# A change to a kernel

A Trainium2 kernel in raw Bass. Each change is traced through the code before it is run; then its result is given, and at the end why.

## The inputs

From the reference program:

~~~python
D_MODEL = 2048
BATCH = 1
SEQ = 256
DEPTH = 1
M_HEADS = 4
M_HEAD_DIM = 256
M_WIDTH = M_HEADS * M_HEAD_DIM
M_CHUNK = 64
M_CONV = 4
A_HEADS = 8
A_HEAD_DIM = 128
A_WIDTH = A_HEADS * A_HEAD_DIM
MOBA_BLOCK = 256
MOBA_TOPK = 3
Q_CHUNK = 16
REL_BUCKETS = 32
REL_MAX_DIST = 128
N_GROUPS = 4
EXP_PER_GROUP = 8
N_EXPERTS = N_GROUPS * EXP_PER_GROUP
TOP_K_IN_GROUP = 2
D_FF_EXPERT = 256
N_BRANCH = 2
RMS_EPS = 1e-6
LN_EPS = 1e-5
IN_COLS = 4 * M_WIDTH + 2 * M_HEADS + 3 * A_WIDTH + N_BRANCH * D_MODEL
kernel_name = 'hybrid_mlstm_moba_hmoe'
_drawn_inputs = setup_inputs
def setup_inputs(seed: int = 0) -> dict:
    key = jax.random.key(seed)
    ks = jax.random.split(key, 20)
    f32 = jnp.float32
    def nrm(k, shape, scale):
        return jax.random.normal(k, shape, f32) * scale
    i_bias = nrm(ks[4], (DEPTH, M_HEADS), 0.1)
    f_bias = jnp.linspace(3.0, 6.0, M_HEADS, dtype=f32)[None, :] + nrm(ks[5], (DEPTH, M_HEADS), 0.1)
    return {
        'x': nrm(ks[0], (BATCH, SEQ, D_MODEL), 1.0),
        'norm1_g': 1.0 + nrm(ks[1], (DEPTH, D_MODEL), 0.02),
        'w_in': nrm(ks[2], (DEPTH, D_MODEL, IN_COLS), D_MODEL ** -0.5),
        'conv_w': nrm(ks[3], (DEPTH, M_CONV, 2 * M_WIDTH), M_CONV ** -0.5),
        'if_bias': jnp.concatenate([i_bias, f_bias], axis=-1),
        'mnorm_g': 1.0 + nrm(ks[6], (DEPTH, M_WIDTH), 0.02),
        'w_branch_m': nrm(ks[7], (DEPTH, M_WIDTH, D_MODEL), M_WIDTH ** -0.5),
        'w_branch_a': nrm(ks[8], (DEPTH, A_WIDTH, D_MODEL), A_WIDTH ** -0.5),
        'w_out': nrm(ks[9], (DEPTH, D_MODEL, D_MODEL), D_MODEL ** -0.5),
        'rel_bias': nrm(ks[10], (REL_BUCKETS, A_HEADS), 0.5),
        'norm2_g': 1.0 + nrm(ks[11], (DEPTH, D_MODEL), 0.02),
        'w_grp': nrm(ks[12], (DEPTH, D_MODEL, N_GROUPS), D_MODEL ** -0.5),
        'b_grp': nrm(ks[13], (DEPTH, N_GROUPS), 0.01),
        'w_exp': nrm(ks[14], (DEPTH, D_MODEL, N_EXPERTS), D_MODEL ** -0.5),
        'b_exp': nrm(ks[15], (DEPTH, N_EXPERTS), 0.01),
        'w1': nrm(ks[16], (DEPTH, N_EXPERTS, D_MODEL, D_FF_EXPERT), D_MODEL ** -0.5),
        'w3': nrm(ks[17], (DEPTH, N_EXPERTS, D_MODEL, D_FF_EXPERT), D_MODEL ** -0.5),
        'w2': nrm(ks[18], (DEPTH, N_EXPERTS, D_FF_EXPERT, D_MODEL), D_FF_EXPERT ** -0.5),
        'final_g': 1.0 + nrm(ks[19], (D_MODEL,), 0.02),
    }
def setup_inputs(seed=0):
    import zlib
    import numpy as np
    out = dict(_drawn_inputs(seed))
    spreads = {}
    factors = {'mnorm_g': 3.285, 'b_grp': 4.928, 'b_exp': 11.581, 'final_g': 8.509, 'norm2_g': 2.76}
    for name, (base, spread) in spreads.items():
        noise = np.random.default_rng([zlib.crc32(name.encode()), seed]).standard_normal(out[name].shape)
        drawn = base * np.exp(spread * noise) if base else spread * noise
        out[name] = __import__('jax').numpy.asarray(drawn.astype(out[name].dtype))
    for name, factor in factors.items():
        out[name] = (out[name] * factor).astype(out[name].dtype)
    return out
~~~

## The kernel

This version passes the check below. Parts that the changes do not touch are left out, as marked.

~~~python
from contextlib import ExitStack, contextmanager
import numpy as np
import concourse.bass as bass
from concourse import mybir
F32 = mybir.dt.float32
F32R = mybir.dt.float32r
I32 = mybir.dt.int32
ALU = mybir.AluOpType
ACT = mybir.ActivationFunctionType
AX = mybir.AxisListType
ds = bass.ds
P = 128
T = 256
TT = T // P
D = 2048
DC = D // P
# ... lines 17 to 21 left out
BUCKETS, MAX_DIST = 32, 128
GROUPS, PER_GROUP = 4, 8
EXPERTS = GROUPS * PER_GROUP
# ... lines 25 to 33 left out
UNIT = 256
HALF_K = DC // 2
RAW = 4
# ... lines 37 to 43 stand in the diff
UNITS_VO = 2 * M_WIDTH // UNIT
UNITS_VA = A_WIDTH // UNIT
UNITS_GATES = 2 * D // UNIT
# ... lines 47 to 56 left out
SLOTS = 64
PAIRS = 2 * T
CHUNKS = T // SLOTS
GROUPS_OUT = TT * D // 512
N_PAIRS = EXPERTS // 2
# ... lines 62 to 67 left out
def bucket_onehot():
    n = np.arange(T)
    half = BUCKETS // 2
    large = half + (np.log(np.maximum(n, 1).astype(np.float32) / half)
                    / np.log(MAX_DIST / half) * (BUCKETS - half)).astype(np.int32)
    bucket = np.where(n < half, n, np.minimum(large, BUCKETS - 1))
# ... lines 74 to 78 left out
class Steps:
    def __init__(self, eng, sem):
        self.eng, self.sem, self.n, self.loops = eng, sem, 0, []
    def done(self, ins):
        ins.then_inc(self.sem, 1)
        self.n += 1
        value = self.n
        for i, per in self.loops:
            value = i * per + value
        self.eng.wait_ge(self.sem, value)
    @contextmanager
    def loop(self, start, end, per):
        entered = self.n
        with self.eng.Fori(start, end) as i:
            self.n -= start * per
            self.loops.append((i, per))
            yield i
            self.loops.pop()
            assert self.n == entered - start * per + per, (self.n - entered + start * per, per)
        self.n = entered + (end - start) * per
def layer(nc, x, norm1_g, w_in, conv_w, if_bias, mnorm_g, w_branch_m, w_branch_a, w_out, rel_bias,
          norm2_g, w_grp, b_grp, w_exp, b_exp, w1, w3, w2, final_g, onehot, out):
    ctx = ExitStack()
    with ctx:
        place = {"at": 2048, "end": 229 * 1000}
        def sb(name, shape, dt=F32, at=None):
            size = int(np.prod(shape[1:])) * 4
            where = place["at"] if at is None else at
            if at is None:
                place["at"] += (size + 31) // 32 * 32
            assert where + size <= place["end"], (name, where + size)
            return nc.alloc_sbuf_tensor_at(name, shape, dt, offset=where)
        def sem(name):
            return ctx.enter_context(nc.semaphore(name))
        KB = 1024
        AT_TOK = place["at"]
        AT_ACT = AT_TOK + 24 * KB
        AT_WRAW = AT_ACT + 32 * KB
        AT_WSPLIT = AT_WRAW + 32 * KB
        AT_GATES = AT_WSPLIT + 32 * KB
        AT_QK = AT_GATES + 32 * KB
        AT_SMALL = AT_QK + 32 * KB
        place["at"] = AT_SMALL
# ... lines 122 to 130 left out
        xg = sb("xg", [P, DC, PAIRS + SLOTS], at=AT_TOK + 16 * KB)
        w13 = [sb("w13_a", [P, 2, DC, FF], at=AT_GATES), sb("w13_b", [P, 2, DC, FF], at=AT_WRAW)]
        AT_W2 = (place["end"] - 16 * KB) // 32 * 32
        w2s = [[sb("w2_a0", [P, FC, D], at=AT_QK + 16 * KB), sb("w2_b0", [P, FC, D], at=AT_WRAW + 32 * KB)],
               [sb("w2_a1", [P, FC, D], at=AT_W2), sb("w2_b1", [P, FC, D], at=AT_WRAW + 48 * KB)]]
        x2lo = sb("x2lo", [P, TT, D], F32R, at=AT_QK)
        x2hi = sb("x2hi", [P, TT, D], F32R, at=AT_TOK)
        fin = sb("fin", [P, TT, D], at=AT_TOK + 16 * KB)
        fin_g = sb("fin_g", [P, D], at=AT_TOK + 32 * KB)
# ... lines 140 to 145 stand in the diff
        mask_st = sb("mask_st", [P, P])
        params = sb("params", [P, PARAM_ROWS])
        g2T = sb("g2T", [P, DC])
        stat = sb("stat", [P, 64])
        power = sb("power", [P, TT])
        AT_PHASE = place["at"]
# ... lines 152 to 165 left out
        AT_CONV = place["at"]
# ... lines 167 to 173 left out
        AT_EARLY = AT_CONV + 20 * KB
# ... lines 175 to 181 left out
        pre = sb("pre", [P, 2, T + CONV - 1], at=AT_CONV + 8 * KB)
        conv = sb("conv", [P, 2, 2, T], at=AT_CONV + 11 * KB)
        csig = sb("csig", [P, 2, T], at=AT_CONV + 16 * KB)
        diag = sb("diag", [P, TT, P], at=AT_CONV + 18 * KB)
        bsum = sb("bsum", [P, 2, 2, T], at=AT_CONV + 4 * KB)
        osum = sb("osum", [P, TT, UNIT], at=AT_CONV + 8 * KB)
        sqs = sb("sqs", [P, TT, UNIT], at=AT_CONV + 10 * KB)
        x2u = sb("x2u", [P, 2, TT, UNIT], at=AT_CONV + 12 * KB)
        x2T = sb("x2T", [P, 2, 2, T], at=AT_CONV + 16 * KB)
        xsq = sb("xsq", [P, TT, D], at=AT_QK)
        place["at"] = AT_PHASE
        wrt = sb("wrt", [P, DC, 64], at=AT_CONV)
        iota_s = sb("iota_s", [P, PAIRS], at=AT_PHASE)
        fold_r = sb("fold_r", [P, GROUPS + EXPERTS], at=AT_CONV + 6400)
        lgT = sb("lgT", [P, T], at=AT_CONV + 6656)
        place["at"] = AT_PHASE + 2 * KB + 256
        brt = sb("brt", [P, GROUPS + EXPERTS])
        sq2 = sb("sq2", [P, TT, UNITS_OUT])
        lr = sb("lr", [P, TT, GROUPS + EXPERTS])
        iota_e = sb("iota_e", [P, EXPERTS])
        AT_HID = place["at"]
        place["at"] += 2 * KB
        iota_c = sb("iota_c", [P, CHUNKS, SLOTS])
# ... lines 205 to 211 stand in the diff
        rank = sb("rank", [P, TT, EXPERTS])
        AT_ONES_R = place["at"]
# ... lines 214 to 228 stand in the diff
        place["at"] = AT_SEL + 4 * KB
        sg = sb("sg", [P, FC * P])
        mix = sb("mix", [P, TT, P])
        spare = sb("spare", [P, 1])
# ... lines 233 to 238 stand in the diff
        hidT = sb("hidT", [P, FC, P], at=AT_HID)
        hid = sb("hid", [P, FC * P], at=AT_HID + KB)
        ps = ctx.enter_context(nc.psum_tensor("ps", [P, 8, 512], F32))
# ... lines 242 to 247 left out
        dve_s, pool_s = sem("dve_step"), sem("pool_step")
# ... lines 249 to 257 left out
 sem(n) for n in ("if_products", "if_copied", "if_summed", "absf_ready", "expf_ready", "onef_ready", "lnf_ready",
# ... lines 259 to 272 left out
        x2_loaded, x2_ready, moe_par, iotas = (sem(n) for n in (
# ... lines 274 to 278 left out
        gexp_go, gexp_done, mk_ready, rank_summed, sel_ready, xg_summed, xg_act, xg_dve, tab_ready = (
            sem(n) for n in ("group_exp_go", "group_exp_done", "chosen_ready", "rank_summed",
                             "selection_ready", "gathered", "gathered_even", "gathered_odd",
                             "table_ready"))
        w13_loaded = [[sem(f"{w}_loaded_{h}") for h in ("first", "second")] for w in ("w1", "w3")]
# ... lines 284 to 286 left out
        xe_ready, h_parts, sg_ready, hid_ready, hid_turned, hidT_ready, y_summed, ys_ready = (
            sem(n) for n in ("xe_ready", "hidden_parts", "hidden_sigmoid", "hid_ready", "hid_turned",
                             "hidT_ready", "ye_summed", "ye_ready"))
        first_quarter = sem("first_quarter_of_w1_used")
        rms_diag_ready, rms_summed, rank_read, x2_whole, x2_final, sel_first, w3_last = (sem(n) for n in (
# ... lines 292 to 299 left out
        dve_x = sem("dve_expert_step")
# ... lines 301 to 314 left out
        tail_banks = (6, 7, 0, 1)
        LAST_COLUMNS = 5
        DVE_SQUARES = (0, 7)
# ... lines 318 to 323 stand in the diff
            with eng.If(most < SLOTS + 1):
                experts(1)
            with eng.Else():
                experts(CHUNKS)
            eng.end_ifs()
        @contextmanager
        def passes(eng, chunks, steps=None, per=0):
            if chunks == 1:
                yield 0
            elif steps is None:
                with eng.Fori(0, chunks) as c:
                    yield c
            else:
                with steps.loop(0, chunks, per) as c:
# ... lines 338 to 340 left out
        def _(sp):
            for t in range(TT):
                sp.dma_start(xin[:, t], x_v[:, t]).then_inc(x_loaded[t], 16)
            def load(slot, src, half):
                if half is not None:
                    sp.wait_ge(split, half + (1 - RAW))
                sp.dma_start(wraw[:, slot], src).then_inc(raw_loaded[slot], 16)
            def pair(col, half):
                for q in range(PAIR_HALVES):
                    load(q, win_v[:, q % 2, :, ds(col + (q // 2) * UNIT, UNIT)],
                         None if half is None else half + q)
# ... lines 352 to 386 left out
            def load_steps(b, e, w, first, end, loaded):
                sp.dma_start(w13[b][:, w, first:end], (w1_v, w3_v)[w][:, e, first:end]).then_inc(loaded, 16)
# ... lines 389 to 394 left out
            for part in range(PARTS):
                sp.wait_ge(split, HALVES - 3 + part)
# ... lines 397 to 404 left out
            def experts(chunks):
                def parts_done(i, part):
                    sp.wait_ge(h_parts, (i - 1) * (PARTS * chunks) + (PARTS * (chunks - 1) + part + 2))
# ... lines 408 to 412 left out
                def rows_free(i):
                    sp.wait_ge(y_summed, (i - 2) * (4 * chunks) + (4 * chunks + 1))
# ... lines 415 to 418 left out
                sp.wait_ge(first_quarter, chunks)
# ... lines 420 to 428 left out
                for n in range(4):
                    sp.wait_ge(y_summed, 4 * (chunks - 1) + n + 2)
# ... lines 431 to 468 left out
            def load_final_g(chunks):
                sp.wait_ge(xe_ready, EXPERTS * chunks)
# ... lines 471 to 480 left out
        def _(pool):
            steps = Steps(pool, pool_s)
            for primed in (silu_done, hm_turned, ha_summed, br_lo, y_sum, y_ready, x2_ready, h_parts,
                           mix_turned, hid_turned, hid_ready, hidT_ready, slots_ready, y_summed, ys_ready, scattered, added):
                pool.sem_inc(primed, 1)
# ... lines 486 to 501 left out
            def root(col, n, turn):
                pool.wait_ge(root_go, turn)
                pool.tensor_tensor(stat[:, col:col + n], stat[:, col:col + n], power[:, 0:n], ALU.pow).then_inc(root_done, 1)
# ... lines 505 to 524 left out
            pool.iota(iota_s[:], pattern=[[1, PAIRS]], base=0, channel_multiplier=0,
                      allow_small_or_imprecise_dtypes=True).then_inc(iotas, 1)
            root(22, TT, M_HEADS + 3)
            pool.wait_ge(routed, 1)
            pool.iota(iota_c[:], pattern=[[SLOTS, CHUNKS], [1, SLOTS]], base=0,
                      channel_multiplier=0, allow_small_or_imprecise_dtypes=True).then_inc(iotas, 1)
# ... lines 531 to 537 left out
        def _(act):
# ... lines 539 to 542 left out
            for t in range(TT):
                act.wait_ge(x_loaded[t], 16)
                act.activation(xsq[:, t, 0:D // 2], xin[:, t, 0:D // 2], ACT.Square,
                               accum_out=stat[:, t:t + 1]).then_inc(squares, 1)
            def round_half(q, turn, half):
                act.wait_ge(raw_loaded[q % RAW], turn)
                if half is not None:
                    act.wait_ge(used, half - 1)
                act.activation(wsplit[:, q % 2, :, 0], wraw[:, q % RAW], ACT.Copy).then_inc(rounded, 1)
# ... lines 552 to 555 left out
            for g in range(DC // 2):
                if g == 0:
                    act.wait_ge(raw_loaded[0], 16)
                    act.activation(wsplit[:, 0, 0:HALF_K // 2, 0], wraw[:, 0, 0:HALF_K // 2], ACT.Copy).then_inc(first_rounded, 1)
                    act.activation(wsplit[:, 0, HALF_K // 2:, 0], wraw[:, 0, HALF_K // 2:], ACT.Copy).then_inc(rounded, 1)
# ... lines 561 to 589 left out
            act.activation(wif[:, :, 0], wif_raw[:], ACT.Copy).then_inc(wif_hi, 1)
# ... lines 591 to 612 left out
            with act.Fori(0, M_HEADS) as i:
# ... lines 614 to 620 left out
                for a in range(2):
# ... lines 622 to 624 left out
                    act.activation(prob[:, a, P:REV], prob[:, a, P:REV], ACT.Exp,
                                   bias=stat[:, 9 + 2 * a:10 + 2 * a],
                                   accum_out=stat[:, 13 + 2 * a:14 + 2 * a]).then_inc(prob_exp, 1)
                for q in range(4, 8):
                    ahead(q)
                for a in range(2):
                    act.wait_ge(ha_summed, i * 2 + (a + 2))
                    act.activation(br_split[:, ds(i * 2 + (8 + a), 1), 0], ps[:, 4 + a, 0:T], ACT.Copy).then_inc(br_hi, 1)
# ... lines 633 to 643 left out
            def y_round(n):
                act.wait_ge(y_sum, n + 2)
                act.activation(act_split[:, ds(n * 2, 2), 0], bsum[:, 0], ACT.Copy).then_inc(y_hi, 1)
# ... lines 647 to 657 left out
            act.dma_start(wrt[:, :, GROUPS:GROUPS + EXPERTS], w_exp.rearrange("(c p) n -> p c n", p=P)).then_inc(moe_par, 16)
            act.dma_start(brt[:, 0:GROUPS], b_grp.partition_broadcast(P)).then_inc(moe_par, 16)
            act.dma_start(brt[:, GROUPS:], b_exp.partition_broadcast(P)).then_inc(moe_par, 16)
            def x2T_copy(u, n):
                act.wait_ge(x2_turned, n + 1)
                act.activation(x2T[:, u], ps[:, u], ACT.Copy).then_inc(x2T_ready, 1)
            def out_unit(i, u, end=False):
                n = i * 2 + u
                cols = ds(i * (2 * UNIT) + u * UNIT, UNIT)
                if not (end and u == 1):
# ... lines 668 to 670 left out
                if not end:
                    round_one(UNIT_OUT, 2 * u + 4, i)
                act.wait_ge(x2_ready, n + 2)
                if end and u == 1:
                    x2T_copy(u, n)
                act.activation(x2hi[:, :, cols], x2u[:, u], ACT.Copy).then_inc(x2hi_ready, 1)
                if end and u == 1:
# ... lines 678 to 688 left out
            out_unit(UNITS_OUT // 2 - 1, 0, end=True)
            out_unit(UNITS_OUT // 2 - 1, 1, end=True)
            act.wait_ge(gexp_go, 1)
            for t in range(TT):
                last = act.activation(rt[:, 4, t, 0:GROUPS], lr[:, t, 0:GROUPS], ACT.Exp, bias=sc[:, 1, t:t + 1],
                                      accum_out=sc[:, 2, t:t + 1])
# ... lines 695 to 701 stand in the diff
                act.wait_ge(h_parts, s * PARTS + 3)
                act.wait_ge(slots_ready, s + 2)
                act.wait_ge(hid_ready, s + 1)
# ... lines 705 to 707 left out
                act.activation(hidT[:].rearrange("p f n -> p (f n)"), ps[:, 1, 0:FC * P], ACT.Copy).then_inc(hidT_ready, 1)
                act.wait_ge(scattered, s * GROUPS_OUT + 1)
            def ys_round(s, n, end):
                act.wait_ge(y_summed, s * 4 + (end + 1))
                act.activation(ys_hi[:, n * 512:end * 512], ps[:, 2 + n:2 + end].rearrange("p a n -> p (a n)"),
                               ACT.Copy).then_inc(ys_rounded, 1)
            def experts(chunks):
                act.activation(spare[:], ident[:, 0:1], ACT.Sigmoid)
                act.wait_ge(x2_whole, TT)
                with act.Fori(0, N_PAIRS if chunks > 1 else LAST) as i:
                    with passes(act, chunks) as c:
                        s = i * chunks + c
# ... lines 720 to 722 left out
                if chunks == 1:
# ... lines 724 to 731 left out
            def final_squares(groups):
                for g in groups:
                    t, n = tail_groups[g]
                    cols = slice(n * 512, (n + 1) * 512)
# ... lines 736 to 738 left out
            by_most(act, experts)
# ... lines 740 to 743 left out
            def scaled(t, cols):
                return act.activation(fin[:, t, cols], x2g[:, t, cols], ACT.Copy, scale=stat[:, 42 + t:43 + t])
            scaled(0, slice(0, D // 2)).then_inc(out_left[0], 1)
            scaled(0, slice(D // 2, D * 3 // 4)).then_inc(out_right[0], 1)
        @block.tensor
        def _(pe):
# ... lines 750 to 807 left out
            def half(kind, q, half_no, unit_no, bank=0):
# ... lines 809 to 932 left out
            n_r = GROUPS + EXPERTS
# ... lines 934 to 947 left out
            def out_pair(i, end=False):
                for u in range(2):
                    kind = token_half_in_place if end and u == 1 else token_half
                    half(kind, 2 * u, i * PAIR_HALVES + (2 * UNIT_OUT + 2 * u), i * 2 + (UNIT_OUT + u), bank=4)
                    route(i - 1, u)
                    half(kind, 2 * u + 1, i * PAIR_HALVES + (2 * UNIT_OUT + 2 * u + 1), None, bank=4)
# ... lines 954 to 967 left out
            out_pair(UNITS_OUT // 2 - 1, end=True)
# ... lines 969 to 973 left out
                last = pe.matmul(ps[:, 3, t * 64:t * 64 + n_r], lgT[:, t * P:(t + 1) * P], fold_r[:], start=True, stop=True)
            last.then_inc(routed, 1)
# ... lines 976 to 987 stand in the diff
            last.then_inc(rms_summed, 1)
            for n in range(WARM_SELECT):
                pe.matmul(ps[:, 6, 0:P], ident[:], ident[:], start=True, stop=True)
            pe.wait_ge(sel_ready, 1)
            pe.wait_ge(x2lo_ready, UNITS_OUT)
# ... lines 993 to 1010 stand in the diff
                pe.wait_ge(mix_ready, s + 1)
                pe.wait_ge(slots_ready, s + 1)
# ... lines 1013 to 1016 left out
            def hidden(i, s, operands, between=((), (), (), ())):
                first = operands[1] is xe_first
                if not first:
                    pe.wait_ge(xe_ready, s * 2 + 2)
                pe.wait_ge(hid_ready, s + 1)
# ... lines 1022 to 1029 stand in the diff
                    pe.wait_ge(w13_loaded[w][h], second_halves if h else i * 32 + (32 + quarters))
                    for k in range(h * PART_K, (h + 1) * PART_K):
                        if isinstance(i, int) and i == LAST and w == 1 and k == DC * 3 // 4:
                            pe.wait_ge(w3_last, 32)
                        for b in range(2):
                            last = pe.matmul(ps[b * SLOTS:(b + 1) * SLOTS, 2 * w, 0:FF], operands[b][:, k], w13[b][:, w, k],
                                             start=k == 0, stop=k == DC - 1)
# ... lines 1037 to 1043 stand in the diff
            def turn(s):
                pe.wait_ge(hid_ready, s + 2)
                pe.wait_ge(hidT_ready, s + 1)
# ... lines 1047 to 1050 left out
            def rows(load_no, s, slot, ns=range(4), pieces=None):
# ... lines 1052 to 1056 left out
                for n in ns:
                    if pieces is not None:
                        pe.wait_ge(pieces[n], 32)
                    for f in range(FC):
                        for b in range(2):
                            last = pe.matmul(ps[b * SLOTS:(b + 1) * SLOTS, 2 + n],
                                             hidT[:, f, b * SLOTS:(b + 1) * SLOTS],
# ... lines 1064 to 1066 left out
            def scatter_group(bank, half, t, n):
                to_tokens = slot_of[:, half, t * P:(t + 1) * P]
# ... lines 1069 to 1071 left out
            def scatter(s, half, groups):
                for g in groups:
# ... lines 1074 to 1076 left out
                    scatter_group(6 + g % 2, half, *group_place(g)).then_inc(scattered, 1)
            def experts(chunks):
                if chunks > 1:
                    def pair_in_chunks(i, load_no, slot, pieces=None):
                        with pe.Fori(0, chunks) as c:
                            s = i * chunks + c
                            hidden(i, s, xe)
# ... lines 1084 to 1087 left out
                    with pe.Fori(0, N_PAIRS // 2 - 2) as j:
                        pair_in_chunks(j * 2 + 1, j, 1)
                        pair_in_chunks(j * 2 + 2, j + 1, 0)
                    pair_in_chunks(LAST - 2, N_PAIRS // 2 - 2, 1)
# ... lines 1092 to 1098 stand in the diff
                    hidden(i, i, xe, [[lambda groups=groups: scatter(i - 1, half, groups)]
                                      for groups in ((0, 1), (2, 3), (), (4, 5))])
                    turn(i)
                    scatter(i - 1, half, (6, 7))
                with pe.Fori(0, N_PAIRS // 2 - 2) as j:
# ... lines 1104 to 1108 left out
                rows(N_PAIRS // 2 - 2, LAST - 2, 1)
# ... lines 1110 to 1126 left out
            by_most(pe, experts)
        @block.vector
        def _(dve):
            steps = Steps(dve, dve_s)
            def split_half(q, half_no):
                dve.wait_ge(rounded, half_no + 1)
                dve.tensor_tensor(wsplit[:, q % 2, :, 1], wraw[:, q % RAW], wsplit[:, q % 2, :, 0].bitcast(F32),
                                  ALU.subtract).then_inc(split, 1)
            def split_one(unit, q, i):
                split_half(q, i * PAIR_HALVES + (2 * unit + q))
            def sum_halves(outs, banks):
                for o, bank in zip(outs, banks):
                    last = dve.tensor_reduce(o, halves_sum(bank), AX.X, ALU.add)
                last.then_inc(acc_free, 1)
            def rms(col, out_col, n, turn):
                dve.tensor_scalar(stat[:, out_col:out_col + n], stat[:, col:col + n], 1.0 / D, RMS_EPS,
# ... lines 1143 to 1172 left out
            for c in range(DC):
# ... lines 1174 to 1176 left out
                dve.scalar_tensor_tensor(act_split[:, c, 1], ps[:, c // 2, (c % 2) * T:(c % 2 + 1) * T],
                                         params[:, G1_ROW + c:G1_ROW + c + 1], act_split[:, c, 0].bitcast(F32),
                                         ALU.mult, ALU.subtract).then_inc(bank_free, 1)
# ... lines 1180 to 1210 left out
            dve.tensor_tensor(wif[:, :, 1], wif_raw[:], wif[:, :, 0].bitcast(F32), ALU.subtract).then_inc(wif_ready, 1)
# ... lines 1212 to 1238 left out
            dve.tensor_tensor(lst[:], lst[:], lsg[:], ALU.subtract).then_inc(ls_ready, 1)
# ... lines 1240 to 1243 left out
            dve.tensor_tensor(aa[:], ifg[:, :, 0:M_HEADS], cum[:], ALU.subtract).then_inc(aa_ready, 1)
# ... lines 1245 to 1273 left out
            dve.tensor_tensor(expm[:], cum[:], negM[:], ALU.subtract).then_inc(mt_ready, 1)
# ... lines 1275 to 1368 left out
            def y_split(n):
                dve.wait_ge(y_hi, n + 1)
                to = act_split[:, ds(n * 2, 2)]
                dve.tensor_tensor(to[:, :, 1], bsum[:, 0], to[:, :, 0].bitcast(F32), ALU.subtract).then_inc(y_ready, 1)
# ... lines 1373 to 1426 left out
            def x2_split(n, u, start):
                dve.wait_ge(x2hi_ready, n + 1)
                cols = ds(start, UNIT)
                dve.tensor_tensor(x2lo[:, :, cols], x2u[:, u], x2hi[:, :, cols].bitcast(F32),
                                  ALU.subtract).then_inc(x2lo_ready, 1)
# ... lines 1432 to 1463 left out
            steps.done(dve.tensor_reduce(stat[:, 20:22], sq2[:], AX.X, ALU.add))
            rms(20, 22, TT, M_HEADS + 3)
            GMAX, GNEG, GSUM, EMAX, E2MAX, E_DIFF, E_EXP, FIRST, W_1, W_2 = range(10)
            def by_token(row, n):
                return sc[:, row].unsqueeze(2).to_broadcast([P, TT, n])
            def first_of(chosen, values, top, n):
                iota_n = iota_e[:, 0:n].unsqueeze(1).to_broadcast([P, TT, n])
                for t in range(TT):
                    last = dve.scalar_tensor_tensor(rt[:, 1, t, 0:n], values[:, t], sc[:, top, t:t + 1], iota_e[:, 0:n],
                                                    ALU.is_ge, ALU.mult)
                steps.done(last)
                steps.done(dve.tensor_reduce(sc[:, FIRST], rt[:, 1, :, 0:n], AX.X, ALU.min))
                steps.done(dve.tensor_tensor(chosen, iota_n, by_token(FIRST, n), ALU.is_equal))
# ... lines 1477 to 1479 left out
            dve.wait_ge(iotas, 1)
            for t in range(TT):
                last = dve.scalar_tensor_tensor(lr[:, t], ps[:, 3, t * 64:t * 64 + n_r], stat[:, 22 + t:23 + t], brt[:],
# ... lines 1483 to 1485 left out
            steps.done(dve.tensor_reduce(sc[:, GMAX], g_log, AX.X, ALU.max))
            first_of(rt[:, 2, :, 0:GROUPS], g_log, GMAX, GROUPS)
            steps.done(dve.tensor_scalar(rt[:, 2, :, 0:GROUPS], rt[:, 2, :, 0:GROUPS], -MASKED, MASKED, ALU.mult, ALU.add))
            for t in range(TT):
                last = dve.tensor_tensor(rt[:, 0, t].rearrange("p (g e) -> p g e", g=GROUPS),
                                         e_log[:, t].rearrange("p (g e) -> p g e", g=GROUPS),
                                         rt[:, 2, t, 0:GROUPS].unsqueeze(2).to_broadcast([P, GROUPS, PER_GROUP]), ALU.add)
            steps.done(last)
            steps.done(dve.tensor_reduce(sc[:, EMAX], rt[:, 0], AX.X, ALU.max))
            dve.tensor_scalar(sc[:, GNEG], sc[:, GMAX], -1.0, None, ALU.mult).then_inc(gexp_go, 1)
            first_of(oh[:, :, 0], rt[:, 0], EMAX, EXPERTS)
            steps.done(dve.scalar_tensor_tensor(rt[:, 0], oh[:, :, 0], 2 * MASKED, rt[:, 0], ALU.mult, ALU.add))
            steps.done(dve.tensor_reduce(sc[:, E2MAX], rt[:, 0], AX.X, ALU.max))
            dve.tensor_tensor(sc[:, E_DIFF], sc[:, E2MAX], sc[:, EMAX], ALU.subtract).then_inc(gexp_go, 1)
            first_of(oh[:, :, 1], rt[:, 0], E2MAX, EXPERTS)
            dve.tensor_tensor(mk[:], oh[:, :, 0], oh[:, :, 1], ALU.add).then_inc(mk_ready, 1)
            x2_split(UNITS_OUT - 1, 1, D - UNIT)
# ... lines 1503 to 1560 stand in the diff
                for b in range(2):
                    for t in range(TT):
                        last = dve.tensor_scalar(mix[:, t, b * SLOTS:(b + 1) * SLOTS],
                                                 iota_c[:, ds(c, 1)].rearrange("p c s -> p (c s)"),
                                                 rank[:, t, ds(i * 2 + b, 1)], wt[:, t, ds(i * 2 + b, 1)],
                                                 ALU.is_equal, ALU.mult)
                last.then_inc(mix_ready, 1)
            def slots(s, half, free_at=None):
# ... lines 1569 to 1572 left out
                dve.tensor_reduce(slot_w[:], turned_mix, AX.X, ALU.max)
                dve.tensor_scalar(slot_of[:, half], turned_mix, 0.0, None, ALU.is_gt)
                steps_x.done(dve.scalar_tensor_tensor(sg[:], turned_mix, 0.0, rms_row[:], ALU.is_gt, ALU.mult,
                                                      accum_out=slot_rms[:, 0:1]))
                dve.tensor_tensor(slot_both[:], slot_rms[:], slot_w[:], ALU.mult).then_inc(slots_ready, 1)
            def gate(s):
                dve.wait_ge(sg_ready, s + 1)
                dve.wait_ge(slots_ready, s + 2)
                steps_x.done(dve.scalar_tensor_tensor(sg[:], ps[:, 0, 0:FF], slot_rms[:, 0:1], sg[:], ALU.mult, ALU.mult))
# ... lines 1582 to 1587 left out
            def ys_split_part(rounded_at, n, end):
                dve.wait_ge(ys_rounded, rounded_at)
                dve.tensor_tensor(ys_lo[n // 2][:, n % 2 * 512:(n % 2 + end - n) * 512],
                                  ps[:, 2 + n:2 + end].rearrange("p a n -> p (a n)"),
                                  ys_hi[:, n * 512:end * 512].bitcast(F32), ALU.subtract).then_inc(ys_ready, 1)
# ... lines 1593 to 1609 left out
            def final_squares(groups):
                for g in groups:
                    t, n = tail_groups[g]
                    cols = slice(n * 512, (n + 1) * 512)
                    dve.wait_ge(x2_final, g + 1)
# ... lines 1615 to 1628 stand in the diff
                            up(s)
                            ys_split(s)
                            add(s, range(GROUPS_OUT))
                    dve.wait_ge(added, N_PAIRS * chunks * GROUPS_OUT + 1)
# ... lines 1633 to 1649 stand in the diff
                    slots(i, half, (i - 1) * GROUPS_OUT + 1)
                    add(i - 1, (0, 1, 2, 3))
# ... lines 1652 to 1662 stand in the diff
                ys_split_part(LAST * 2 + 2, 1, 2)
                tail_add((0, 1))
                final_squares(DVE_SQUARES[:1])
                ys_split_part(LAST * 2 + 3, 2, 3)
                tail_add((2,))
# ... lines 1668 to 1673 stand in the diff
            steps_f.done(dve.tensor_reduce(stat[:, 40:42], sq2[:, :, 0:4], AX.X, ALU.add))
            rms(40, 42, TT, M_HEADS + 4)
            dve.wait_ge(fing_loaded, 16)
            dve.wait_ge(x2g_ready, LAST_COLUMNS)
            for n in range(2):
                cols = slice(n * 512, (n + 1) * 512)
                dve.tensor_scalar(fin[:, 1, cols], x2g[:, 1, cols], stat[:, 43:44], None, ALU.mult).then_inc(out_left[1], 1)
            dve.wait_ge(x2_final, GROUPS_OUT)
            for t, n in ((1, 2), (1, 3), (0, 3)):
                cols = slice(n * 512, (n + 1) * 512)
                dve.scalar_tensor_tensor(fin[:, t, cols], x2[:, t, cols], stat[:, 42 + t:43 + t], fin_g[:, cols],
# ... lines 1685 to 1704 left out
~~~

## The check

Each version is built for the chip and then run in the instruction-level simulator with its race detector on. The run must end, and the outputs must be finite and agree with the reference within bounds. A version can fail by a data race, a semaphore race, a deadlock, NaN or inf, wrong values, a read of memory that it has not written, or a refusal by the build. The simulator fills memory that was never written with NaN and refuses most reads of bytes that still belong to an earlier tile.

## Change 1, to the kernel above

~~~diff
--- before.py
+++ after.py
@@ -37,7 +37,6 @@
 PAIR_HALVES = 4
 WARM = 12
 WARM_ROUTE, WARM_SELECT = 18, 6
-EARLY = 12
 HALF_LEAD, NO_LEAD = 5, 8
 UNITS_QK = 2 * M_WIDTH // UNIT
 UNITS_QKA = 2 * A_WIDTH // UNIT
@@ -140,6 +139,7 @@
         x2g = sb("x2g", [P, TT, D], at=AT_GATES)
         ident = sb("ident", [P, P])
         ones = sb("ones", [P, P])
+        AT_UPTO = place["at"]
         upto = sb("upto", [P, P])
         before = sb("before", [P, P])
         mask_ts = sb("mask_ts", [P, P])
@@ -205,7 +205,7 @@
         assert place["at"] - 3 * KB - 256 < AT_CONV, "what is written while w_out streams"
         rt = sb("rt", [P, 5, TT, EXPERTS])
         sc = sb("sc", [P, 12, TT])
-        table = sb("table", [P, 2, EXPERTS])
+        table = sb("table", [P, TT, EXPERTS])
         oh = sb("oh", [P, TT, 2, EXPERTS])
         mk = sb("mk", [P, TT, EXPERTS], F32R)
         wt = sb("wt", [P, TT, EXPERTS])
@@ -214,15 +214,17 @@
         ones_r = sb("ones_r", [P, P], F32R)
         before_r = sb("before_r", [P, P], F32R)
         pos = sb("pos", [P, TT, EXPERTS])
-        starts = sb("starts", [P, EXPERTS, CHUNKS])
-        starts_i = sb("starts_i", [1, EXPERTS, CHUNKS], I32)
+        starts_i = sb("starts_i", [1, TT, EXPERTS, CHUNKS], I32)
         most_i = sb("most_i", [1, 1], I32)
         AT_SEL = place["at"]
-        sel = sb("sel", [P, TT, PAIRS], F32R)
+        sel = sb("sel", [P, TT, T], F32R)
+        starts = sb("starts", [1, TT, EXPERTS, CHUNKS], at=AT_SEL + 3 * KB + 256)
+        tile_sum = sb("tile_sum", [P, EXPERTS])
         rms_diag = sb("rms_diag", [P, TT, P])
         assert place["at"] <= AT_W2
         xe = [sb("xe_a", [P, DC, SLOTS], at=AT_QK), sb("xe_b", [P, DC, SLOTS], at=AT_QK + 4 * KB)]
         xe_first = sb("xe_first", [P, DC, SLOTS], at=AT_TOK + 52 * KB)
+        window = sb("window", [P, DC // 2, SLOTS], at=AT_UPTO)
         ys_hi = sb("ys_hi", [P, D], F32R, at=AT_QK + 8 * KB)
         ys_lo = [sb("ys_lo_left", [P, D // 2], F32R, at=AT_TOK + 52 * KB),
                  sb("ys_lo_right", [P, D // 2], F32R, at=AT_SEL)]
@@ -233,6 +235,8 @@
         slot_w = sb("slot_w", [P, 1])
         slot_rms = sb("slot_rms", [P, 1])
         slot_both = sb("slot_both", [P, 1])
+        first_tile = sb("first_tile", [P, EXPERTS])
+        keep = sb("keep", [P, 2, SLOTS])
         assert place["at"] <= AT_W2
         slot_of = sb("slot_of", [P, 2, T], F32R, at=AT_PHASE)
         rms_row = sb("rms_row", [P, T], at=AT_ONES_R)
@@ -318,6 +322,14 @@
         LAST = N_PAIRS - 1
         def gather_bank(c):
             return (c + 2) % 8 if c < 14 else c - 12
+        DVE_GATHERED = (1, 4, 7, 10)
+        def evicted(c):
+            on_dve = sum(d <= c for d in DVE_GATHERED)
+            return (xg_dve, on_dve) if c in DVE_GATHERED else (xg_act, c + 1 - on_dve)
+        def all_evicted(eng, end):
+            on_dve = sum(d < end for d in DVE_GATHERED)
+            eng.wait_ge(xg_act, end - on_dve)
+            eng.wait_ge(xg_dve, on_dve)
         def by_most(eng, experts):
             eng.wait_ge(tab_ready, 1)
             most = eng.value_load(most_i[0:1, 0:1], min_val=0, max_val=T)
@@ -695,7 +707,14 @@
             last.then_inc(gexp_done, 1)
             act.wait_ge(gexp_go, 2)
             act.activation(sc[:, 6], sc[:, 5], ACT.Exp).then_inc(gexp_done, 1)
-            for c in range(0, DC, 2):
+            act.wait_ge(rank_summed, 1)
+            act.activation(first_tile[:], ps[:, 1, 2 * EXPERTS:3 * EXPERTS], ACT.Copy).then_inc(rank_read, 1)
+            act.activation(rank[:], ps[:, 1, 0:2 * EXPERTS].rearrange("p (t e) -> p t e", t=TT), ACT.Copy).then_inc(rank_read, 1)
+            act.wait_ge(rms_summed, 1)
+            act.activation(rms_row[:], ps[:, 0, 0:T], ACT.Copy).then_inc(rank_read, 1)
+            for c in range(DC):
+                if c in DVE_GATHERED:
+                    continue
                 act.wait_ge(xg_summed, c + 1)
                 act.activation(xg[:, c, 0:PAIRS], ps[:, gather_bank(c)], ACT.Copy, scale=g2T[:, c:c + 1]).then_inc(xg_act, 1)
             def silu_and_turn(s):
@@ -976,12 +995,9 @@
             for n in range(WARM_ROUTE):
                 pe.matmul(ps[:, 6, 0:P], ident[:], ident[:], start=True, stop=True)
             pe.wait_ge(mk_ready, 1)
-            pe.matmul(ps[:, 1, 0:EXPERTS], before_r[:], mk[:, 0], start=True, stop=True)
-            pe.matmul(ps[:, 1, EXPERTS:2 * EXPERTS], ones_r[:], mk[:, 0], start=True, stop=False)
-            pe.matmul(ps[:, 1, EXPERTS:2 * EXPERTS], before_r[:], mk[:, 1], start=False, stop=True)
-            for t in range(TT):
-                last = pe.matmul(ps[:, 1, 2 * EXPERTS:3 * EXPERTS], ones_r[:], mk[:, t], start=t == 0, stop=t == TT - 1)
-            last.then_inc(rank_summed, 1)
+            chosen = mk[:].rearrange("p t e -> p (t e)")
+            pe.matmul(ps[:, 1, TT * EXPERTS:2 * TT * EXPERTS], ones_r[:], chosen, start=True, stop=True)
+            pe.matmul(ps[:, 1, 0:TT * EXPERTS], before_r[:], chosen, start=True, stop=True).then_inc(rank_summed, 1)
             pe.wait_ge(rms_diag_ready, 1)
             for t in range(TT):
                 last = pe.matmul(ps[:, 0, t * P:(t + 1) * P], ones[:], rms_diag[:, t], start=True, stop=True)
@@ -993,18 +1009,19 @@
             parts = [part[:].rearrange("p t (q c) -> p t c q", c=DC) for part in (x2hi, x2lo)]
             def gather(c, t):
                 for k, part in enumerate(parts):
-                    last = pe.matmul(ps[:, gather_bank(c)], part[:, t, c], sel[:, t], start=t == 0 and k == 0,
-                                     stop=t == TT - 1 and k == 1)
+                    last = pe.matmul(ps[:, gather_bank(c), t * T:(t + 1) * T], part[:, t, c], sel[:, t], start=k == 0,
+                                     stop=k == 1)
                 if t == TT - 1:
                     last.then_inc(xg_summed, 1)
             for t in range(TT):
                 pe.wait_ge(sel_ready, t + 1)
-                for c in range(8):
-                    if t == 0 and c == 6:
-                        pe.wait_ge(rank_read, 1)
+                for c in range(4):
                     gather(c, t)
-            for c in range(8, DC):
-                pe.wait_ge((xg_act, xg_dve)[c % 2], (c - (8 if c < 14 else 6)) // 2 + 1)
+            for c in range(4, DC):
+                if c == 6:
+                    pe.wait_ge(rank_read, 4)
+                if c >= 8:
+                    pe.wait_ge(*evicted(c - (8 if c < 14 else 6)))
                 for t in range(TT):
                     gather(c, t)
             def turn_mix(s):
@@ -1022,8 +1039,6 @@
                 for part in range(PARTS):
                     w, h = divmod(part, 2)
                     if first and part < 2:
-                        pe.wait_ge(xg_act, (EARLY, DC)[part] // 2)
-                        pe.wait_ge(xg_dve, (EARLY, DC)[part] // 2)
                         pe.wait_ge(xe_ready, part + 1)
                     second_halves = {0: 32, LAST - 1: 96, LAST: 128}.get(i, 64) if isinstance(i, int) else 64
                     quarters = 32 if w == 0 and not (isinstance(i, int) and i == 0) else 0
@@ -1037,7 +1052,7 @@
                         if isinstance(i, int) and i == 0 and part == 0 and k == DC // 4 - 1:
                             last.then_inc(first_quarter, 1)
                     last.then_inc(h_parts, 1)
-                    if part == 0:
+                    if part == (1 if first else 0):
                         turn_mix(s)
                     for more in between[part]:
                         more()
@@ -1092,7 +1107,7 @@
                     pair_in_chunks(LAST - 1, None, 0, w2_fourteenth)
                     pair_in_chunks(LAST, None, 1, w2_last)
                     return
-                hidden(0, 0, (xg[:, :, 0:SLOTS], xe_first))
+                hidden(0, 0, (xg[:, :, PAIRS:], xe_first))
                 turn(0)
                 rows(0, 0, 0)
                 def hidden_and_scatter(i, half):
@@ -1503,58 +1518,85 @@
             for t in range(TT):
                 last = dve.tensor_scalar(rms_diag[:, t], ident[:], stat[:, 22 + t:23 + t], None, ALU.mult)
             last.then_inc(rms_diag_ready, 1)
-            dve.memset(table[:, 1, 0:1], 0.0)
+            dve.memset(table[:, 0, 0:1], 0.0)
             dve.wait_ge(rank_summed, 1)
             ranks = ps[:, 1, 0:2 * EXPERTS].rearrange("p (t e) -> p t e", t=TT)
-            steps.done(dve.tensor_tensor_scan(table[:, 1, 1:], ones[:, 0:EXPERTS - 1], ps[:, 1, 2 * EXPERTS:3 * EXPERTS - 1],
-                                              0.0, ALU.mult, ALU.add))
-            steps.done(dve.tensor_tensor(pos[:], ranks, table[:, 1:2].to_broadcast([P, TT, EXPERTS]), ALU.add))
+            steps.done(dve.tensor_tensor_scan(table[:].rearrange("p t e -> p (t e)")[:, 1:], ones[:, 0:2 * EXPERTS - 1],
+                                              ps[:, 1, 2 * EXPERTS:4 * EXPERTS - 1], 0.0, ALU.mult, ALU.add))
+            steps.done(dve.tensor_tensor(pos[:], ranks, table[:], ALU.add))
             for k in range(2):
                 last = dve.tensor_tensor(rt[:, k], oh[:, :, k], pos[:], ALU.mult)
             steps.done(last)
             steps.done(dve.tensor_reduce(stat[:, 44:48], rt[:, 0:2].rearrange("p k t e -> p (k t) e"), AX.X, ALU.add))
             for t in range(TT):
-                dve.tensor_scalar(sel[:, t], iota_s[:], stat[:, 44 + t:45 + t], None, ALU.is_equal).then_inc(sel_first, 1)
-                if t == 1:
-                    dve.tensor_copy(rank[:], ranks)
-                    dve.tensor_copy(table[:, 0], ps[:, 1, 2 * EXPERTS:3 * EXPERTS])
-                    dve.wait_ge(rms_summed, 1)
-                    dve.tensor_copy(rms_row[:], ps[:, 0, 0:T]).then_inc(rank_read, 1)
+                slots_t = iota_s[:, t * T:(t + 1) * T]
+                dve.tensor_scalar(sel[:, t], slots_t, stat[:, 44 + t:45 + t], None, ALU.is_equal).then_inc(sel_first, 1)
                 dve.wait_ge(sel_first, t + 1)
-                dve.scalar_tensor_tensor(sel[:, t], iota_s[:], stat[:, 46 + t:47 + t], sel[:, t].bitcast(F32),
+                dve.scalar_tensor_tensor(sel[:, t], slots_t, stat[:, 46 + t:47 + t], sel[:, t].bitcast(F32),
                                          ALU.is_equal, ALU.add).then_inc(sel_ready, 1)
-            dve.wait_ge(gexp_done, 2)
-            steps.done(dve.tensor_scalar(sc[:, W_1], sc[:, E_EXP], 1.0, None, ALU.add))
-            steps.done(dve.tensor_tensor(sc[:, W_1], sc[:, W_1], sc[:, GSUM], ALU.mult))
-            steps.done(dve.reciprocal(sc[:, W_1], sc[:, W_1]))
-            steps.done(dve.tensor_tensor(sc[:, W_2], sc[:, W_1], sc[:, E_EXP], ALU.mult))
-            steps.done(dve.tensor_tensor(wt[:], oh[:, :, 0], by_token(W_1, EXPERTS), ALU.mult))
-            steps.done(dve.tensor_tensor(rt[:, 3], oh[:, :, 1], by_token(W_2, EXPERTS), ALU.mult))
-            dve.tensor_tensor(wt[:], wt[:], rt[:, 3], ALU.add)
-            dve.tensor_reduce(stat[:, 35:36], table[:, 0], AX.X, ALU.max)
-            for c in range(CHUNKS):
-                last = dve.tensor_scalar(starts[:, :, c], table[:, 1], float(c * SLOTS), float(PAIRS), ALU.add, ALU.min)
-            steps.done(last)
-            dve.tensor_copy(starts_i[:], starts[0:1])
-            dve.tensor_copy(most_i[:], stat[0:1, 35:36]).then_inc(tab_ready, 1)
-            dve.memset(xg[:, :, PAIRS:], 0.0)
-            steps_x = Steps(dve, dve_x)
-            def starts_of(i, c, experts=(0, 1)):
-                return [dve.value_load(starts_i[0:1, ds(i * 2 + b, 1), ds(c, 1)], min_val=0, max_val=PAIRS) for b in experts]
-            def gathered(first, end):
-                for c in range(first, end, 2):
+            def gathered(chunks_of_k):
+                for c in chunks_of_k:
                     dve.wait_ge(xg_summed, c + 1)
                     dve.tensor_scalar(xg[:, c, 0:PAIRS], ps[:, gather_bank(c)], g2T[:, c:c + 1], None, ALU.mult).then_inc(xg_dve, 1)
-                dve.wait_ge(xg_act, end // 2)
-                dve.wait_ge(xg_dve, end // 2)
+            def weights():
+                dve.wait_ge(gexp_done, 2)
+                steps.done(dve.tensor_scalar(sc[:, W_1], sc[:, E_EXP], 1.0, None, ALU.add))
+                steps.done(dve.tensor_tensor(sc[:, W_1], sc[:, W_1], sc[:, GSUM], ALU.mult))
+                steps.done(dve.reciprocal(sc[:, W_1], sc[:, W_1]))
+                steps.done(dve.tensor_tensor(sc[:, W_2], sc[:, W_1], sc[:, E_EXP], ALU.mult))
+                steps.done(dve.tensor_tensor(wt[:], oh[:, :, 0], by_token(W_1, EXPERTS), ALU.mult))
+                steps.done(dve.tensor_tensor(rt[:, 3], oh[:, :, 1], by_token(W_2, EXPERTS), ALU.mult))
+                dve.tensor_tensor(wt[:], wt[:], rt[:, 3], ALU.add)
+                steps.done(dve.tensor_tensor(rank[:, 1], rank[:, 1], first_tile[:], ALU.add))
+            gathered(DVE_GATHERED[:1])
+            dve.wait_ge(rank_read, 3)
+            dve.wait_ge(iotas, 2)
+            by_chunk = iota_c[0:1, :, 0:1].rearrange("p c s -> p s c").to_broadcast([1, EXPERTS, CHUNKS])
+            dve.tensor_tensor(starts[:, 0], table[0:1, 0].unsqueeze(2).to_broadcast([1, EXPERTS, CHUNKS]), by_chunk, ALU.add)
+            dve.tensor_tensor(tile_sum[:], first_tile[:], ps[:, 1, 3 * EXPERTS:4 * EXPERTS], ALU.add)
+            steps.done(dve.tensor_tensor(table[0:1, 1], table[0:1, 1], first_tile[0:1], ALU.subtract))
+            dve.tensor_reduce(stat[:, 35:36], tile_sum[:], AX.X, ALU.max).then_inc(rank_read, 1)
+            steps.done(dve.tensor_tensor(starts[:, 1], table[0:1, 1].unsqueeze(2).to_broadcast([1, EXPERTS, CHUNKS]), by_chunk,
+                                         ALU.add))
+            steps.done(dve.tensor_scalar(starts_i[:], starts[:], float(PAIRS), None, ALU.min))
+            dve.tensor_copy(most_i[:], stat[0:1, 35:36]).then_inc(tab_ready, 1)
+            gathered(DVE_GATHERED[1:3])
+            steps_x = Steps(dve, dve_x)
+            def starts_of(i, c, places=((0, 0), (1, 0), (0, 1), (1, 1))):
+                return [dve.value_load(starts_i[0:1, t:t + 1, ds(i * 2 + b, 1), ds(c, 1)], min_val=0, max_val=PAIRS)
+                        for t, b in places]
+            def keep_of(i, c):
+                for b in range(2):
+                    last = dve.tensor_scalar(keep[:, b], iota_c[:, ds(c, 1)].rearrange("p c s -> p (c s)"),
+                                             first_tile[:, ds(i * 2 + b, 1)], None, ALU.is_lt)
+                return last
+            def kept(b, n):
+                return keep[:, b].bitcast(I32).unsqueeze(1).to_broadcast([P, n, SLOTS])
             def make_x2():
                 for t in range(TT):
                     dve.tensor_tensor(x2[:, t], x2hi[:, t].bitcast(F32), x2lo[:, t].bitcast(F32), ALU.add).then_inc(x2_whole, 1)
                 dve.wait_ge(x2_whole, TT)
-            def copy_tokens(starts_at, s):
+            def copy_tokens(starts_at, i, c, s):
                 dve.wait_ge(h_parts, s * PARTS + 1)
-                for b, at in enumerate(starts_at):
-                    dve.tensor_copy(xe[b][:], xg[:, :, ds(at, SLOTS)]).then_inc(xe_ready, 1)
+                steps_x.done(keep_of(i, c))
+                spare_slots = xg[:, :, PAIRS:]
+                for b in range(2):
+                    steps_x.done(dve.tensor_copy(spare_slots, xg[:, :, ds(starts_at[2 * b], SLOTS)]))
+                    dve.tensor_copy(xe[b][:], xg[:, :, ds(starts_at[2 * b + 1], SLOTS)])
+                    dve.drain()
+                    steps_x.done(dve.copy_predicated(xe[b][:], kept(b, DC), spare_slots))
+                    dve.sem_inc(xe_ready, 1)
+            def first_tokens(starts_at, half):
+                first_second, second_first, second_second = starts_at
+                ks = slice(half * (DC // 2), (half + 1) * (DC // 2))
+                all_evicted(dve, (half + 1) * (DC // 2))
+                dve.tensor_copy(xg[:, ks, PAIRS:], xg[:, ks, ds(first_second, SLOTS)])
+                dve.tensor_copy(window[:], xg[:, ks, ds(second_first, SLOTS)])
+                dve.tensor_copy(xe_first[:, ks], xg[:, ks, ds(second_second, SLOTS)])
+                dve.drain()
+                dve.copy_predicated(xg[:, ks, PAIRS:], kept(0, DC // 2), xg[:, ks, 0:SLOTS])
+                steps_x.done(dve.copy_predicated(xe_first[:, ks], kept(1, DC // 2), window[:]))
+                dve.sem_inc(xe_ready, 1)
             def make_mix(i, c, s):
                 dve.wait_ge(mix_turned, s + 1)
                 dve.wait_ge(iotas, 2)
@@ -1615,14 +1657,16 @@
                     dve.scalar_tensor_tensor(fin[:, t, cols], x2[:, t, cols], 1.0, x2[:, t, cols], ALU.mult, ALU.mult,
                                              accum_out=sq2[:, t, n:n + 1]).then_inc(squares3, 1)
             def experts(chunks):
-                steps_x.n = 0
+                steps_x.n, steps.n = 0, routing_steps
                 if chunks > 1:
-                    gathered(1, DC)
+                    gathered(DVE_GATHERED[3:])
+                    all_evicted(dve, DC)
+                    weights()
                     make_x2()
-                    with steps_x.loop(0, N_PAIRS, 2 * chunks) as i:
-                        with steps_x.loop(0, chunks, 2) as c:
+                    with steps_x.loop(0, N_PAIRS, 7 * chunks) as i:
+                        with steps_x.loop(0, chunks, 7) as c:
                             s = i * chunks + c
-                            copy_tokens(starts_of(i, c), s)
+                            copy_tokens(starts_of(i, c), i, c, s)
                             make_mix(i, c, s)
                             slots(s, 0, s * GROUPS_OUT + 1)
                             gate(s)
@@ -1633,17 +1677,18 @@
                     dve.memset(spare[:], 0.0).then_inc(x2_final, GROUPS_OUT)
                     final_squares(DVE_SQUARES)
                     return
-                second, = starts_of(0, 0, (1,))
-                gathered(1, EARLY)
-                dve.tensor_copy(xe_first[:, 0:EARLY], xg[:, 0:EARLY, ds(second, SLOTS)]).then_inc(xe_ready, 1)
-                gathered(EARLY + 1, DC)
-                dve.tensor_copy(xe_first[:, EARLY:], xg[:, EARLY:, ds(second, SLOTS)]).then_inc(xe_ready, 1)
+                first_starts = starts_of(0, 0, ((1, 0), (0, 1), (1, 1)))
+                steps_x.done(keep_of(0, 0))
+                first_tokens(first_starts, 0)
+                gathered(DVE_GATHERED[3:])
+                first_tokens(first_starts, 1)
+                weights()
                 make_mix(0, 0, 0)
                 make_x2()
                 slots(0, 0)
                 gate(0)
                 up(0)
-                copy_tokens(starts_of(1, 0), 1)
+                copy_tokens(starts_of(1, 0), 1, 0, 1)
                 make_mix(1, 0, 1)
                 def pair(i, half):
                     ys_split(i - 1)
@@ -1652,11 +1697,11 @@
                     gate(i)
                     up(i)
                     add(i - 1, (4, 5, 6, 7))
-                with steps_x.loop(0, N_PAIRS // 2 - 1, 4) as j:
+                with steps_x.loop(0, N_PAIRS // 2 - 1, 14) as j:
                     for n in (1, 2):
                         i = j * 2 + n
                         pair(i, n % 2)
-                        copy_tokens(starts_of(i + 1, 0), i + 1)
+                        copy_tokens(starts_of(i + 1, 0), i + 1, 0, i + 1)
                         make_mix(i + 1, 0, i + 1)
                 pair(LAST, 1)
                 ys_split_part(LAST * 2 + 1, 0, 1)
@@ -1668,6 +1713,7 @@
                 ys_split_part(LAST * 2 + 4, 3, 4)
                 tail_add((3, 4, 5, 6, 7))
                 final_squares(DVE_SQUARES[1:])
+            routing_steps = steps.n
             by_most(dve, experts)
             dve.wait_ge(squares3, GROUPS_OUT)
             steps_f = Steps(dve, squares_total)
~~~

### Trace

1. Hunks in order. `EARLY` is removed. `AT_UPTO` marks the address of `upto`. `table` becomes [P,TT,EXPERTS], the same bytes. `starts` moves to one partition, mostly inside the old `sel` area, and `starts_i` gains a TT axis. `sel` shrinks to [P,TT,T], and `tile_sum`, `window`, `first_tile` and `keep` are added. `DVE_GATHERED`, `evicted` and `all_evicted` are new. ACT copies bank 1 into `first_tile` and `rank` and bank 0 into `rms_row`, then evicts 12 of the 16 chunks. PE ranks each token tile by itself, gathers 256 columns per tile, and gets new waits. `hidden` loses its xg waits and turns the first mix after part 1. DVE gets a scan over 63 counts, `weights`, predicated merges, and step counts of 7 and 14.

2. Space. Before `AT_SEL`, `starts` 512 + `starts_i` 512 becomes `starts_i` 2*32*4*4 = 1024, so `AT_SEL` stays put. Inside it: `sel` 0..2048, `tile_sum` ..2176, `rms_diag` ..3200, `starts` 3328..4352. `sg` begins at 4096, so it shares 256 bytes with `starts`. `starts` is last read by `steps.done(dve.tensor_scalar(starts_i[:], starts[:], ...))`, before `tab_ready`, and `sg` is written only inside `experts`. The overlap is ordered.

3. Does the tail still satisfy `place["at"] <= AT_W2`? `AT_SMALL` = 2048+184*1024 = 190464 and `AT_W2` = 212608, which leaves 22144. The six 512-byte squares, `g2T`, `stat` and `power` take 3424 plus `params`. From `AT_PHASE`: 2304+160+64+288+128+2048+1024 = 6016; `rt` through `wt` gives 8672; `rank`, `ones_r`, `before_r` and `pos` give 10208; `starts_i` and `most_i` 11264; +4096 = 15360; `sg`, `mix`, `spare` and three words 17536; `first_tile` 128 and `keep` 512 give 18176. That leaves 544 bytes for `params`, or 136 rows. `PARAM_ROWS` and lines 122 to 130 are left out; 128 rows would fit.

4. `window` is 8*64*4 = 2048 bytes over `upto`, `before`, `mask_ts` and `mask_st`, exactly 4*512. Its first write is in `first_tokens`, after `xg_act` and `xg_dve`, hence after the rank matmul that needs `before_r`. The earlier readers belong to the mixer phase; no printed line in the expert phase reads those squares.

5. Ranking. `ones_r` writes columns 64..127 of bank 1 and `before_r` writes 0..63, each a single matmul with `start=True`. The second clears only bits, so the first group's data stay. The scan takes 63 counts, columns 64..126, into `table` entries 1..63, with entry 0 from the memset. Each tile has 128*2 = 256 pairs, so `table[1,0]` is 256. `iota_s[:, t*T:(t+1)*T]` therefore matches positions 0..255 and 256..511.

6. Gather groups: `start=k == 0, stop=k == 1` over 256 columns. In one bank the t=0 group is finished before t=1 starts, so a cleared bit loses nothing.

7. Bank reuse. c=0..5 use banks 2..7, c=6 bank 0, c=7 bank 1, c=8..13 banks 2..7, c=14 bank 2, c=15 bank 3. c=8 waits `evicted(0)` = act 1; c=9, dve 1; c=12, `evicted(4)` = dve 2; c=13, act 4; c=14, `evicted(8)` = act 9-3 = 6. ACT's order is 0,2,3,5,6,8, so its sixth is 8. c=15 waits act 7, which is chunk 9. All match.

8. Can this circle? PE at c=6 waits `rank_read` 4: three from ACT and one from DVE's `tensor_reduce(stat[:, 35:36], ...)`. Before that one, DVE waits `xg_summed` 2, given in the c<4 loop after `sel_ready` 2. ACT needs `rank_summed` and `rms_summed`; `rms_diag` is issued before DVE's own wait. Chunks 4 and 7 are evicted after `rank_read` is complete. DVE evicts chunk 10 after `first_tokens(..., 0)`, which needs only act 5 (0,2,3,5,6) and dve 3 (1,4,7). No cycle appears. DVE's wait for 3 can be met only by ACT, since DVE's own increment comes later.

9. Do ACT and DVE meet in bank 1? After `rank_summed`, ACT reads columns 64..95 and 0..63 while DVE's scan and `pos` read the same bank, unordered. The Trainium skill's PSUM page says that a ScalarE read against a VectorE read in one bank and quadrant raises a collision on silicon. Both are reads, so no value can differ by order; whether the race detector counts a pair of reads is not shown. This stays open as a risk. `tile_sum`'s later read of bank 1 is ordered by `rank_read` 3.

10. Other ACT results: `rms_row` covers `ones_r` and `before_r`, whose matmuls ended before `rank_summed`. `weights` adds `first_tile` to `rank[:, 1]` after `rank_read` 3, and a step wait precedes `make_mix`.

11. Starts. Tile 1 uses `table[1] - first_tile + c*64`, so slot r ≥ first_tile lands on tile-1 pair r - first_tile. It is at least 256-128, never negative. The clip at 512 touches only windows with no real tile-1 token. `by_chunk` is [1,1,4] broadcast to [1,32,4].

12. The memset of `xg[:, :, PAIRS:]` is gone: can NaN be read there? Pair 0: the first copy into the spare reads at 256-count, ending by 320; the others end by 448, all evicted columns. With `copy_tokens`, the tile-0 window starts at most at 256+192 = 448 and ends at 512. A tile-1 window may run into the spare, but the spare has just been written in full and waited for. The question closes on `steps_x.done(dve.tensor_copy(spare_slots, ...))`.

13. Merge order. In `first_tokens`, three copies, then `dve.drain()`, then two predicated copies; the skill says that a drain waits for the engine to go idle. The mask is fp32 1.0 or 0.0 viewed as I32, so it is nonzero where wanted, and all operands start at partition 0. `sem_inc(xe_ready, 1)` follows a step wait, so it signals finished data.

14. PE side. Part 0 of pair 0 waits `xe_ready` 1 (k 0..7), part 1 waits 2; later pairs want s*2+2, and each `copy_tokens` adds two. Bank 0 (chunk 6) is free by `all_evicted(8)`, and bank 2 (chunk 14) by `xe_ready` 2. The spare, pair 0's operand, is overwritten by `copy_tokens(..., 1)` only after `h_parts` 5, that is one primed plus four parts.

15. Steps: `copy_tokens` has 1+2*2 = 5, `slots` 1, `gate` 1, so 7; two pairs make 14. `steps.n = routing_steps` restores the count in both branches, and `routing_steps` is bound before `by_most` is called.

16. Weighing: every count and range closes. The riskiest new access is the spare window read without its memset, closed by the waited copy that fills it. The unordered bank 1 reads of step 9 are the main doubt, then the tight space. The forecast is a pass.

Verdict before the run: it passes the check (chance of passing: 72 in 100).

### Result

The version failed with a data race.

~~~text
PsumBankConflict: PSUM bank conflict (core 0): Activation READ(ps) and the earlier DVE READ(ps) both use PSUM bank 1, partitions 0-31, and nothing orders them: the earlier instruction is DVE instruction #606 and engine Activation is only synchronized with DVE instructions through #601.
Prior Instruction I-7553 : DVE TensorScalarPtr wait:S[rank_summed]>=1 out=[dt.float32@table_129_set+1:[[64, 128], [1, 63]]] in=[dt.float32@ones_71_set:[[128, 128], [1, 63]], 0, dt.float32@ps_set+576:[[4096, 128], [1, 63]]] op0=AluOpType.mult reverse0=False op1=AluOpType.add reverse1=False apply_transpose=False is_tensor_scalar_addr=False is_scalar_tensor_tensor=True is_tensor_tensor_scan=True negate_second_output=False  update:S[dve_step]++1
Current Instruction I-1706 : ACT Activation wait:S[rank_summed]>=1 out=[dt.float32@first_tile_156_set:[[32, 128], [1, 32]]] in=[dt.float32@ps_set+576:[[4096, 128], [1, 32]], 0, 1, 0] func=ActivationFunctionType.Copy  update:S[ranks_and_rms_row_read]++1
~~~

## Trying a fix

Step 9 found it: the DVE read of `ps` is the 63-count scan at 576, the ACT read is the `first_tile` copy; both wait only for `rank_summed`. The copies, moved to ACT, need an order after `pos` too. `sel_first` 1 already supplies it.

~~~diff
--- before.py
+++ after.py
@@ -709,4 +709,5 @@
             act.activation(sc[:, 6], sc[:, 5], ACT.Exp).then_inc(gexp_done, 1)
             act.wait_ge(rank_summed, 1)
+            act.wait_ge(sel_first, 1)
             act.activation(first_tile[:], ps[:, 1, 2 * EXPERTS:3 * EXPERTS], ACT.Copy).then_inc(rank_read, 1)
             act.activation(rank[:], ps[:, 1, 0:2 * EXPERTS].rearrange("p (t e) -> p t e", t=TT), ACT.Copy).then_inc(rank_read, 1)
~~~

DVE raises `sel_first` only after waiting for the scan and `pos`, so both ACT copies follow its early bank 1 reads; `tile_sum` already waits `rank_read` 3. The uncounted second increment follows the counted first one. No circle appears, since DVE needs nothing from these copies before its first selection. No space or step count changes. Faults hidden so far, chiefly in the drained predicated merges or their race tracking, remain the main risk, but a pass is likelier. Chance of passing: 72 in 100.

The patched version passed the check.

The run confirms that ordering both ACT copies after DVE's scan and `pos` clears the conflict; the patched version was not run on a chip. The patch cures the fault, with more order than needed: `sel_first` 1 also waits for the two `rt` products, the reduction into `stat[:, 44:48]` and the first selection. An increment tied to `pos` would do.

## Why change 1 failed

Two engines on one PSUM bank and quadrant must be kept apart, reads against reads included: the message applies this rule, and the Trainium skill's PSUM page gives it. That page measured ScalarE against VectorE reads raising the error on every execute, mostly with wrong data, so a chip is harmed when the accesses overlap. This kernel on a chip: not run. Before the change DVE alone read these results.

The trace in hindsight. Step 9 reached the exact place, called the reads unordered and cited the bank rule. It then discounted the finding with "Both are reads, so no value can differ by order", assumed without checking. The cited PSUM page says the opposite: colliding readers mostly get wrong data. Two `wait_ge(rank_summed, 1)` lines, with no wait between ACT and DVE, were enough to decide.

Step 16 named these reads as the main doubt and still forecast a pass; its "every count and range closes" does not cover ordering.

The `pos` read against ACT's two copies is a further unordered pair by the same code; the message does not name it, and the patched version orders it by the same `sel_first` wait. The remaining step 9 claim holds: the `tile_sum` read was ordered after both ACT copies by `rank_read` 3.

To carry over. When a change moves some accesses to a PSUM bank to another engine, check that a wait orders the two engines' accesses to that bank and quadrant, even when both only read; a shared wait on the TensorE producer does not order them against each other.
